# A change to a kernel

A Trainium2 kernel in raw Bass. Each change is traced through the code before it is run; then its result is given, and at the end why.

## The inputs

From the reference program:

~~~python
D_MODEL = 1024
BATCH = 1
SEQ = 1024
DEPTH = 1
DEC_BATCH = 8
DEC_SEQ = 8
PAST_LEN = 2048
PAGE_SIZE = 128
MIX_WIDTH = D_MODEL
DA_WIDTH = MIX_WIDTH // 2
DA_HEAD_DIM = 64
DA_HEADS = DA_WIDTH // (2 * DA_HEAD_DIM)
HG_WIDTH = MIX_WIDTH - DA_WIDTH
HG_EXPAND = 128
HG_HEADS = HG_WIDTH // HG_EXPAND
HG_DV = HG_WIDTH // HG_HEADS
HG_CHUNK = 64
Q_BLOCK = 128
N_GROUPS = 4
EXPERTS_PER_GROUP = 4
N_EXPERTS = N_GROUPS * EXPERTS_PER_GROUP
TOP_K_INNER = 2
EXPERT_FF = D_MODEL // 4
IN_COLS = 3 * DA_WIDTH + 4 * HG_WIDTH
EPS = 1e-6
NEG_INF = -1e30
kernel_name = "hymba_diffattn_hgrn2_hiermoe_step"
~~~

The reference program's inputs, by name, type and shape:

~~~text
x_prompt: float32 [1, 1024, 1024]
x_sample: float32 [8, 8, 1024]
cache_k: float32 [1, 160, 128, 4, 128]
cache_v: float32 [1, 160, 128, 4, 128]
state_hgrn: float32 [1, 8, 4, 128, 128]
page_table: int32 [8, 16]
norm1_w: float32 [1, 1024]
w_in: float32 [1, 1024, 3584]
q_norm_w: float32 [1, 64]
k_norm_w: float32 [1, 64]
lambda_q1: float32 [1, 64]
lambda_k1: float32 [1, 64]
lambda_q2: float32 [1, 64]
lambda_k2: float32 [1, 64]
subln_w: float32 [1, 128]
hg_lb: float32 [2, 512]
hg_norm_w: float32 [1, 128]
w_out: float32 [1, 1024, 1024]
norm2_w: float32 [1, 1024]
w_router_grp: float32 [1, 1024, 4]
b_router_grp: float32 [1, 4]
w_router_exp: float32 [1, 1024, 16]
b_router_exp: float32 [1, 16]
w_gate: float32 [1, 16, 1024, 256]
w_up: float32 [1, 16, 1024, 256]
w_down: float32 [1, 16, 256, 1024]
~~~

## The kernel

This version passes the check below. Parts that the changes do not touch are left out, as marked.

~~~python
from contextlib import ExitStack
import concourse.bass as bass
from concourse import mybir
F32 = mybir.dt.float32
F32R = mybir.dt.float32r
I32 = mybir.dt.int32
U8 = mybir.dt.uint8
ALU = mybir.AluOpType
ACT = mybir.ActivationFunctionType
AX = mybir.AxisListType
D = 1024
KD = D // 128
SEQ = 1024
NT = SEQ // 128
DB, DS = 8, 8
NS = DB * DS
TOK = SEQ + NS
TILES = NT + 1
GROUPS = [(0, 384), (384, 384), (768, 320)]
HEADS = 4
PAGE = 128
PAGES = 16
PG = 4
NPG = PAGES // PG
NE, NG, EG = 16, 4, 4
FF = 256
TOP = 2
# ... lines 28 to 34 stand in the diff
NEG = -1e30
LAM_INIT = 0.2
# ... lines 37 to 40 left out
class Steps:
    def __init__(self, eng, sem):
        self.eng, self.sem, self.n, self.turn, self.per = eng, sem, 0, 0, 0
# ... lines 44 to 46 left out
    def wait(self):
        self.eng.wait_ge(self.sem, self.turn * self.per + self.n)
    def begin(self, turn, per):
        self.turn, self.per, self.start = turn, per, self.n
# ... lines 51 to 53 left out
        self.turn, self.per = 0, 0
# ... lines 55 to 58 left out
def build(nc, a, out):
    with ExitStack() as ctx:
        m = Named()
# ... lines 62 to 69 stand in the diff
        m.qw = sb("qw", [128, 1])
        m.kw = sb("kw", [128, 1])
        m.subw = sb("subw", [128, 1])
        m.hgw = sb("hgw", [128, 1])
        m.coef = sb("coef", [128, 2])
        m.lb = sb("lb", [128, HEADS])
# ... lines 76 to 88 stand in the diff
                m.xl = early.enter_context(nc.sbuf_tensor("xl", [128, KD, TOK], F32R))
                norm_phase(nc, a, m)
# ... lines 91 to 94 left out
        with ExitStack() as late:
            sb = lambda n, s, dt=F32: late.enter_context(nc.sbuf_tensor(n, s, dt))
            m.ring = sb("ring", [128, RING * (UP + DOWN)])
            m.slot_from = sb("slot_from", [128, SLOTS], I32)
            m.slot_to = sb("slot_to", [128, SLOTS], I32)
            m.slot_w = sb("slot_w", [128, SLOTS])
            m.tile_expert = sb("tile_expert", [1, SLOTS], I32)
            m.tile_ring = sb("tile_ring", [1, SLOTS], I32)
            m.cum = sb("cum", [1, NE], I32)
            m.expert_in = [late.enter_context(nc.semaphore(f"expert_in{r}")) for r in range(RING)]
            mix_phase(nc, a, m)
            moe_phase(nc, a, out, m)
def scope(nc, ctx):
    sb = lambda n, s, dt=F32: ctx.enter_context(nc.sbuf_tensor(n, s, dt))
    made = []
    def sem(n):
        made.append(ctx.enter_context(nc.semaphore(n)))
        return made[-1]
    sem.made = made
    return sb, sem
# ... lines 115 to 121 stand in the diff
    wu_d = a.w_up[0, :, :, :].rearrange("e (k p) f -> e p k f", p=128)
    wd_d = a.w_down[0, :, :, :].rearrange("e (k p) n -> e p k n", p=128)
    sp.dma_start(up[:, :, 0:FF], wg_d[e, :, :, :]).then_inc(m.expert_in[r], 16)
    sp.dma_start(up[:, :, FF:2 * FF], wu_d[e, :, :, :]).then_inc(m.expert_in[r], 16)
    sp.dma_start(down, wd_d[e, :, :, :]).then_inc(m.expert_in[r], 16)
def column(v, n):
    return v.rearrange("(p o) -> p o", o=1)
def norm_phase(nc, a, m):
    with ExitStack() as ctx:
        sb, sem = scope(nc, ctx)
        xb = sb("n_xb", [128, 2, D])
# ... lines 133 to 142 left out
        hs = sb("n_hs", [128, HEADS])
        x_in = [sem("n_x_in0"), sem("n_x_in1")]
        w_in = sem("n_w_in")
# ... lines 146 to 169 left out
        def _(pool):
# ... lines 171 to 176 left out
            step(pool.affine_select(out=m.ident[:, :], in_=m.ident[:, :], compare_op=ALU.not_equal, fill=1.0,
                                    base=0, pattern=[[-1, 128]], channel_multiplier=1))
            step(pool.affine_select(out=m.causal[:, :], in_=m.causal[:, :], compare_op=ALU.is_ge, fill=NEG,
                                    base=0, pattern=[[-1, 128]], channel_multiplier=1))
# ... lines 181 to 185 left out
            pool.sem_inc(split, 2)
            def rest(t, u, n):
                pool.wait_ge(rounded, t + 1)
                tok = bass.ds(t * 128, n)
                pool.tensor_tensor(m.xl[:, :, tok], xt[:, u, :, 0:n], m.xh[:, :, tok], ALU.subtract).then_inc(split, 1)
# ... lines 191 to 197 left out
        def _(sp):
            def load(t, u, free):
# ... lines 200 to 203 left out
                sp.dma_start(xb[0:n, u, :], src).then_inc(x_in[u], 16)
            load(0, 0, None)
            load(1, 1, None)
            with nc.allow_non_contiguous_dma("small weight vectors"):
                for dst, src in SMALL:
                    sp.dma_start(dst, src).then_inc(w_in, 16)
# ... lines 210 to 214 left out
        def _(act):
            step = Steps(act, act_step)
            def scale_tile(t, u, n, turn):
                act.wait_ge(x_in[u], turn * 16 + 16)
# ... lines 219 to 226 left out
                act.activation(xs[0:n, u, :], xb[0:n, u, :], ACT.Copy, scale=rs[0:n, u:u + 1]).then_inc(xs_ready, 1)
# ... lines 228 to 260 left out
        def _(dve):
            step = Steps(dve, dve_step)
            dve.wait_ge(w_in, 16 * len(SMALL))
# ... lines 264 to 274 left out
            dve.sem_inc(small, 1)
# ... lines 276 to 299 left out
def proj_phase(nc, a, out, m):
# ... lines 301 to 304 left out
    with ExitStack() as ctx:
        sb, sem = scope(nc, ctx)
# ... lines 307 to 311 left out
        w_in = [sem("p_w_in0"), sem("p_w_in1")]
# ... lines 313 to 416 left out
def attention_phase(nc, a, out, m):
# ... lines 418 to 420 left out
    with ExitStack() as ctx:
        sb, sem = scope(nc, ctx)
# ... lines 423 to 437 left out
        w_in, w_rounded, w_ready = sem("a_w_in"), sem("a_w_rounded"), sem("a_w_ready")
        z_done, z_read, z_left = sem("a_z_done"), sem("a_z_read"), sem("a_z_left")
        pool_gate = sem("a_pool_gate")
        half_read = sem("a_half_read")
        v_in = sem("a_v_in")
# ... lines 443 to 452 left out
        a_ready, at_done, at_ready, av_done = sem("a_a_ready"), sem("a_at_done"), sem("a_at_ready"), sem("a_av_done")
# ... lines 454 to 705 left out
def hgrn_phase(nc, a, out, m):
# ... lines 707 to 713 left out
    with ExitStack() as ctx:
        sb, sem = scope(nc, ctx)
# ... lines 716 to 734 left out
        v_in, vblk_in, s_in = ([sem(f"h_{n}{u}") for u in range(2)] for n in ("v_in", "vblk_in", "s_in"))
# ... lines 736 to 750 left out
        def halves(t, lv):
# ... lines 752 to 1035 left out
        def _(dve):
# ... lines 1037 to 1044 left out
            def cumulate(h):
# ... lines 1046 to 1050 left out
                dve.tensor_tensor_scan(b[:, :], keep[:, :], lf[:, :], 0.0, ALU.mult, ALU.add).then_inc(b_ready, 1)
            def with_keys(h):
                dve.wait_ge(b_ready, h + 1)
                dve.wait_ge(lnk_ready, h + 1)
                dve.tensor_tensor(bk[:, :], b[:, :], bk[:, :], ALU.subtract).then_inc(bk_ready, 1)
# ... lines 1056 to 1063 left out
            def subs(h, lv):
# ... lines 1065 to 1071 left out
                dve.tensor_tensor(xo, bo, br, ALU.subtract).then_inc(sub_done, 1)
# ... lines 1073 to 1092 left out
            def states(h):
# ... lines 1094 to 1097 left out
                for t in range(NT):
# ... lines 1099 to 1103 left out
                    dve.scalar_tensor_tensor(S[:, t + 1, :], S[:, t, :], eB[:, u, t:t + 1], p, ALU.mult, ALU.add).then_inc(s_step, 1)
            def sample_states(h):
                u = h % 2
                dve.wait_ge(s_in[u], (h // 2 + 1) * 16)
                for n in range(DB):
# ... lines 1109 to 1111 left out
                    dve.scalar_tensor_tensor(Sn[:, n, :], Ss[:, u, n, :], eB[:, u, NT + n:NT + n + 1], p,
                                             ALU.mult, ALU.add).then_inc(sn_step, 1)
# ... lines 1114 to 1164 left out
def decode_phase(nc, a, out, m):
    KEYS = PAGES * PAGE
    KR = 3
    with ExitStack() as ctx:
        sb, sem = scope(nc, ctx)
        pt = sb("d_pt", [1, DB * PAGES], I32)
        K = sb("d_K", [128, KR, PG, 512])
        V = sb("d_V", [128, 2, PAGES, 512])
        Vn = sb("d_Vn", [DS, 2, 512])
# ... lines 1174 to 1196 left out
        pt_in, q4_in = sem("d_pt_in"), sem("d_q4_in")
        k_in = [sem(f"d_k_in{n}") for n in range(KR)]
        v_in = [sem(f"d_v_in{n}") for n in range(2 * NPG)]
        vn_in = [sem("d_vn_in0"), sem("d_vn_in1")]
# ... lines 1201 to 1203 left out
        group_done, av_done, acc_ready, picked, o_ready = (sem(f"d_{n}") for n in (
            "group_done", "av_done", "acc_ready", "picked", "o_ready"))
        o_squared, o_meaned, o_read, ro_ready = (sem(f"d_{n}") for n in ("o_squared", "o_meaned", "o_read", "ro_ready"))
        iota_done, setup_step, dve_step = sem("d_iota_done"), sem("d_setup_step"), sem("d_dve_step")
        block = ctx.enter_context(nc.Block())
        flat = m.ps[:, :, :].rearrange("p b n -> p (b n)")
        kc = a.cache_k[0, :, :, :, :].rearrange("n p h e -> n p (h e)")
# ... lines 1211 to 1216 stand in the diff
            for q in range(4):
# ... lines 1218 to 1251 stand in the diff
            pool.memset(pat1[:, :], 0.0).then_inc(iota_done, 1)
            pool.iota(pr[:, :], [[0, 1]], base=0, channel_multiplier=1).then_inc(iota_done, 1)
            pool.iota(tk[:, :], [[1, DS]], base=0, channel_multiplier=0).then_inc(iota_done, 1)
            pool.wait_ge(iota_done, 4)
            for p, base in ((pat0, 0), (pat1, -DS)):
# ... lines 1257 to 1262 stand in the diff
                pe.wait_ge(kt_ready, b * NPG + NPG)
                if b:
# ... lines 1265 to 1287 left out
            def transpose_new(b):
                if b:
                    pe.wait_ge(o_ready, b)
                pe.transpose(PT_NEW, P[:, b % 2, KEYS:KEYS + DS], m.ident[:, :]).then_inc(new_done, 1)
            def values(b, g):
                n = b * NPG + g
                pe.wait_ge(pt_ready, n + 1)
                pe.wait_ge(v_in[b % 2 * NPG + g], (b // 2 + 1) * PG * 16)
# ... lines 1296 to 1302 left out
                ins.then_inc(group_done, 1)
            def new_values(b):
                pe.wait_ge(new_read, b + 1)
                pe.wait_ge(vn_in[b % 2], (b // 2 + 1) * 16)
# ... lines 1307 to 1309 left out
                ins.then_inc(av_done, 1)
# ... lines 1311 to 1337 left out
        def _(act):
            load_ln_exp(nc, act)
            def map_out(b, g):
                n = b * NPG + g
                act.wait_ge(pt_done, n + 1)
                if n >= 2:
                    act.wait_ge(group_done, n - 1)
                act.activation(PT[:, n % 2, :], m.ps[:, 5 + n % 2, :], ACT.Copy).then_inc(pt_ready, 1)
            def exps(b):
                act.wait_ge(max_ready, b + 1)
                if b >= 2:
                    act.wait_ge(pt_done, (b - 1) * NPG)
# ... lines 1350 to 1363 left out
            act.wait_ge(o_ready, DB)
# ... lines 1365 to 1369 left out
            act.activation(ro[:, :, :], ro[:, :, :], ACT.Exp, scale=-0.5).then_inc(ro_ready, 1)
        @block.vector
        def _(dve):
            setup = Steps(dve, setup_step)
            step = Steps(dve, dve_step)
            def keys(b, g):
                n = b * NPG + g
                dve.wait_ge(k_in[n % KR], (n // KR + 1) * PG * 16)
# ... lines 1378 to 1380 left out
                dve.transpose(KT[:, :, g * PG:g * PG + PG, :], i).then_inc(kt_ready, 1)
            def maximum(b):
# ... lines 1383 to 1385 left out
                dve.sem_inc(new_scores_read, 1)
# ... lines 1387 to 1390 left out
            def sums(b):
# ... lines 1392 to 1398 left out
                if b:
                    dve.wait_ge(av_done, b)
                dve.tensor_copy(PTn[:, :], PT_NEW).then_inc(new_read, 1)
            def collect(b):
                dve.wait_ge(av_done, b + 1)
# ... lines 1404 to 1433 left out
def mix_phase(nc, a, m):
    NR = NG + NE
    with ExitStack() as ctx:
        sb, sem = scope(nc, ctx)
        WS = 4
# ... lines 1439 to 1449 stand in the diff
        gm, gz, tm, v1, v2, w1, w2 = (sb(f"m_{n}", [128, TILES]) for n in ("gm", "gz", "tm", "v1", "v2", "w1", "w2"))
        t4, ohg, oh1, oh2, es, ge = (sb(f"m_{n}", [128, TILES, EG]) for n in ("t4", "ohg", "oh1", "oh2", "es", "ge"))
        t16 = sb("m_t16", [128, TILES, NG, EG])
        sel1, sel2, sel, pos = (sb(f"m_{n}", [128, TILES, NE]) for n in ("sel1", "sel2", "sel", "pos"))
        pre = sb("m_pre", [128, TILES + 1, NE])
        before = sb("m_before", [128, 128])
        valid = sb("m_valid", [128, TILES])
# ... lines 1457 to 1463 stand in the diff
        posi, posr, poss = (sb(f"m_{n}", [128, TOP, TILES], I32) for n in ("posi", "posr", "poss"))
        empty = sb("m_empty", [128, SLOTS])
        one16 = sb("m_one16", [128, NE])
        cnt, tl, cumf, base = (sb(f"m_{n}", [128, NE]) for n in ("cnt", "tl", "cumf", "base"))
        cnti, tli = sb("m_cnti", [128, NE], I32), sb("m_tli", [128, NE], I32)
        posf = sb("m_posf", [128, 2, TILES])
# ... lines 1470 to 1475 stand in the diff
        gate = sem("m_gate")
        w_rounded, w_split, mix_rounded, mix_split = (sem(f"m_{n}") for n in (
# ... lines 1478 to 1483 left out
        y_stored, spare_stored = [sem("m_y_stored0"), sem("m_y_stored1")], sem("m_spare_stored")
# ... lines 1485 to 1491 left out
        def _(sp):
            def load_x(t):
                u, n = t % 2, rows(t)
                src = xp[t, :, :] if t < NT else a.x_sample.rearrange("b t d -> (b t) d")
                sp.dma_start(xb[0:n, u, :], src).then_inc(x_in[u], 16)
            def store(t):
                u, n = t % 2, rows(t)
# ... lines 1499 to 1505 stand in the diff
                if k >= WS:
                    sp.wait_ge(w_split, k - WS + 1)
# ... lines 1508 to 1511 left out
            with nc.allow_non_contiguous_dma("small router weights"):
                sp.dma_start(wr[:, :, 0:NG], wrg).then_inc(wr_in, 16)
# ... lines 1514 to 1528 stand in the diff
                sp.wait_ge(stored[1], 16 * (TILES // 2))
        @block.gpsimd
        def _(pool):
            step = Steps(pool, pool_step)
            def do(ins):
                step(ins)
                step.wait()
            def split_mix(t):
                u, n = t % 2, rows(t)
                if t >= 2:
                    pool.wait_ge(mixed, 2 * (t - 1))
                    pool.sem_inc(gate, 1)
                pool.tensor_copy(mh[:, u, :, 0:n], m.mixT[:, :, cols(t)]).then_inc(mix_rounded, 1)
                pool.wait_ge(mix_rounded, t + 1)
                pool.tensor_tensor(ml[:, u, :, 0:n], m.mixT[:, :, cols(t)], mh[:, u, :, 0:n], ALU.subtract).then_inc(mix_split, 1)
# ... lines 1544 to 1549 left out
            do(pool.affine_select(out=before[:, :], in_=before[:, :], compare_op=ALU.is_ge, fill=1.0,
                                  base=0, pattern=[[-1, 128]], channel_multiplier=1))
            do(pool.memset(valid[:, :], 1.0))
            do(pool.memset(valid[NS:128, NT:TILES], 0.0))
            do(pool.memset(pre[:, 0, :], 0.0))
# ... lines 1555 to 1561 stand in the diff
            for j in range(TOP):
                do(pool.memset(value[NS:128, j, NT, 0:1], 0.0))
            for t in range(2, TILES):
                split_mix(t)
        POOL_ALL = EG + 7 + 2 * TOP + 4 - 1
        @block.tensor
        def _(pe):
# ... lines 1569 to 1602 left out
            def count():
# ... lines 1604 to 1606 left out
                pe.matmul(m.ps[:, 1, 0:TILES * NE], m.ones[:, :], s, start=True, stop=True).then_inc(counted, 1)
# ... lines 1608 to 1623 left out
        def _(act):
            load_ln_exp(nc, act)
            for k in range(KD):
                act.wait_ge(wo_in[k % WS], (k // WS + 1) * 16)
                act.activation(woh[:, k, :], wst[:, k % WS, :], ACT.Copy).then_inc(w_rounded, 1)
            step = Steps(act, act_step)
            for t in range(TILES):
# ... lines 1631 to 1641 left out
                act.activation(hs[0:n, u, :], xb[0:n, u, :], ACT.Copy, scale=ss[0:n, u:u + 1]).then_inc(hs_ready, 1)
# ... lines 1643 to 1647 left out
        def _(dve):
            step = Steps(dve, dve_step)
            def add_x(t):
                u, n = t % 2, rows(t)
                dve.wait_ge(x_in[u], (t // 2 + 1) * 16)
                for b in range(2):
                    dve.wait_ge(mixed, 2 * t + b + 1)
                    c = slice(b * 512, b * 512 + 512)
                    dve.tensor_tensor(xb[0:n, u, c], m.ps[0:n, 2 * u + b, :], xb[0:n, u, c], ALU.add).then_inc(h_ready, 1)
            for k in range(KD):
                dve.wait_ge(w_rounded, k + 1)
                dve.tensor_tensor(wol[:, k, :], wst[:, k % WS, :], woh[:, k, :], ALU.subtract).then_inc(w_split, 1)
            dve.wait_ge(pool_step, POOL_ALL)
            add_x(0)
            for t in range(TILES):
# ... lines 1663 to 1665 left out
                for b in range(2):
                    dve.wait_ge(transposed, 2 * t + b + 1)
                    i = m.ps[:, 4 + b, :].rearrange("p (c n) -> p c n", c=4)[:, :, 0:n]
                    wn = m.n2w[:, 4 * b:4 * b + 4].unsqueeze(2).to_broadcast([128, 4, n])
                    dve.tensor_tensor(xT[:, u, 4 * b:4 * b + 4, 0:n], i, wn, ALU.mult).then_inc(evacuated, 1)
# ... lines 1671 to 1673 left out
                dve.tensor_tensor(LG[0:n, t, :], m.ps[0:n, 6 + u, 0:NR], br[0:n, :], ALU.add).then_inc(logits, 1)
            dve.wait_ge(logits, TILES)
            wide = lambda x: x[:, :].unsqueeze(2).to_broadcast([128, TILES, EG])
            def do(ins):
                step(ins)
                step.wait()
# ... lines 1680 to 1688 left out
            dve.sem_inc(shifted, 1)
# ... lines 1690 to 1699 left out
            dve.sem_inc(v_diff, 1)
            dve.wait_ge(exp2_done, 1)
            do(dve.tensor_scalar(w1[:, :], w2[:, :], 1.0, None, ALU.add))
            do(dve.reciprocal(w1[:, :], w1[:, :]))
            do(dve.tensor_tensor(w1[:, :], w1[:, :], gz[:, :], ALU.mult))
            do(dve.tensor_tensor(w2[:, :], w2[:, :], w1[:, :], ALU.mult))
            for j, w in enumerate((w1, w2)):
# ... lines 1707 to 1713 stand in the diff
            dve.sem_inc(sel_ready, 1)
            dve.wait_ge(counted, 1)
            for t in range(TILES):
                do(dve.scalar_tensor_tensor(pre[:, t + 1, :], m.ps[:, 1, t * NE:t * NE + NE], 128.0, pre[:, t, :],
# ... lines 1718 to 1724 stand in the diff
            do(dve.tensor_tensor(pos[:, :, :], m.ps[:, 0, 0:TILES * NE].rearrange("p (t e) -> p t e", e=NE),
                                 pre[:, 0:TILES, :], ALU.add))
            do(dve.tensor_tensor(pos[:, :, :], pos[:, :, :], base[:, :].unsqueeze(1).to_broadcast([128, TILES, NE]), ALU.add))
            for n, s in enumerate((sel1, sel2)):
# ... lines 1729 to 1733 left out
            for j in range(TOP):
# ... lines 1735 to 1742 left out
                dve.sem_inc(placed, 1)
            do(dve.tensor_copy(m.cum[:, :], cumf[0:1, :]))
            do(dve.tensor_tensor(over[:, :, :], tilef[:, :].unsqueeze(2).to_broadcast([1, SLOTS, NE]),
                                 cumf[0:1, :].unsqueeze(1).to_broadcast([1, SLOTS, NE]), ALU.is_ge))
# ... lines 1747 to 1871 stand in the diff
                    for k in range(KD):
                        ins = pe.matmul(m.ps[:, 2 + u, :], xgT[:, u, k, :], up_k[:, bass.ds(r * KD + k, 1), :].squeeze(1),
                                        start=(k == 0), stop=(k == KD - 1))
                    ins.then_inc(up_done, 1)
# ... lines 1876 to 1889 stand in the diff
                    for b in range(2):
                        for f in range(FC):
                            ins = pe.matmul(m.ps[:, 6 + b, :], hT[:, u, f * 128:f * 128 + 128],
                                            down_w[:, bass.ds(r * FC + f, 1), b * 512:b * 512 + 512].squeeze(1),
                                            start=(f == 0), stop=(f == FC - 1))
                        ins.then_inc(tile_done if b else down_done, 1)
                def nothing():
                    for b in range(2):
                        pe.matmul(m.ps[:, 6 + b, 0:EG], hT[:, u, 0:128], down_w[:, 0, 0:EG],
# ... lines 1899 to 1993 stand in the diff
_OUTS = [("y_prompt", (1, SEQ, D)), ("y_sample", (DB, DS, D)), ("k_prompt", (1, 1, SEQ, HEADS, 128)),
         ("v_prompt", (1, 1, SEQ, HEADS, 128)), ("hgrn_prompt", (1, 1, HEADS, 128, 128)),
         ("k_sample", (1, DB, DS, HEADS, 128)), ("v_sample", (1, DB, DS, HEADS, 128)),
         ("hgrn_sample", (1, DB, HEADS, 128, 128))]
# ... lines 1998 to 2007 left out
    for name, shape in _OUTS:
# ... lines 2009 to 2012 left out
~~~

## The check

Each version is built for the chip and then run in the instruction-level simulator with its race detector on. The run must end, and the outputs must be finite and agree with the reference within bounds. A version can fail by a data race, a semaphore race, a deadlock, NaN or inf, wrong values, a read of memory that it has not written, or a refusal by the build. The simulator fills memory that was never written with NaN and refuses most reads of bytes that still belong to an earlier tile.

## Change 1, to the kernel above

~~~diff
--- before.py
+++ after.py
@@ -28,7 +28,7 @@
 FC = FF // 128
 UP, DOWN = KD * 2 * FF, FC * D
 SLOTS = (TOP * 1088 - NE) // 128 + NE
-RING = 2
+RING = 3
 LEVELS = 7
 SAMPLE_LEVELS = 3
 EPS = 1e-6
@@ -62,8 +62,6 @@
         sb = lambda n, s, dt=F32: ctx.enter_context(nc.sbuf_tensor(n, s, dt))
         m.ident = sb("ident", [128, 128])
         m.ones = sb("ones", [128, 128])
-        m.halves = sb("halves", [128, 128])
-        m.causal = sb("causal", [128, 128])
         m.eps = sb("eps", [128, 1])
         m.n1w = sb("n1w", [128, KD])
         m.n2w = sb("n2w", [128, KD])
@@ -76,13 +74,15 @@
         m.lb1 = sb("lb1", [128, HEADS])
         m.mixT = sb("mixT", [128, KD, TOK])
         m.hn_rows = nc.dram_tensor("hn_rows", (TOK, D), F32, kind="Internal").ap()
-        m.y_rows = nc.dram_tensor("y_rows", (TOK + 128, D), F32, kind="Internal").ap()
+        m.y_rows = nc.dram_tensor("y_rows", (TOK + 256, D), F32, kind="Internal").ap()
         m.zT = nc.dram_tensor("zT", (3, HEADS, 128, TOK), F32, kind="Internal").ap()
         m.zi = nc.dram_tensor("zi", (HEADS, TOK, 128), F32, kind="Internal").ap()
         m.ps = ctx.enter_context(nc.psum_tensor("ps", [128, 8, 512], F32))
         m.z_stored, m.v_stored = (ctx.enter_context(nc.semaphore(n)) for n in ("z_stored", "v_stored"))
         with ExitStack() as middle:
             m.qbd = middle.enter_context(nc.sbuf_tensor("qbd", [128, HEADS, DB, 32], F32))
+            m.halves = middle.enter_context(nc.sbuf_tensor("halves", [128, 128], F32))
+            m.causal = middle.enter_context(nc.sbuf_tensor("causal", [128, 128], F32))
             m.kS = middle.enter_context(nc.sbuf_tensor("kS", [128, HEADS, NS], F32))
             with ExitStack() as early:
                 m.xh = early.enter_context(nc.sbuf_tensor("xh", [128, KD, TOK], F32R))
@@ -115,7 +115,8 @@
 def load_ln_exp(nc, act):
     act.add_instruction(mybir.InstLoadActFuncSet(name=nc.get_next_instruction_name(), engine=mybir.EngineType.Activation,
                                                  act_func_set_id=LN_EXP_SET, ins=[], outs=[]))
-def load_expert(sp, a, m, e, r):
+def load_expert(sp, a, m, n):
+    e, r = n % NG * EG + n // NG, n % RING
     up = m.ring[:, r * UP:r * UP + UP].rearrange("p (k f) -> p k f", k=KD)
     down = m.ring[:, RING * UP + r * DOWN:RING * UP + r * DOWN + DOWN].rearrange("p (f n) -> p f n", f=FC)
     wg_d = a.w_gate[0, :, :, :].rearrange("e (k p) f -> e p k f", p=128)
@@ -1211,6 +1212,11 @@
         vc = a.cache_v[0, :, :, :, :].rearrange("n p h e -> n p (h e)")
         S_NEW, PT_NEW, OT = m.ps[:, 4, 0:DS], m.ps[0:DS, 4, 128:256], m.ps[:, 4, 256:256 + HEADS * DS]
         ACC = m.ps[:, 7, 0:128]
+        def page_numbers(b, g, engine):
+            _, pages = nc.values_load_multi_w_load_instructions(
+                pt[0:1, b * PAGES + g * PG:b * PAGES + g * PG + PG], engines=[engine], min_val=0,
+                max_val=a.cache_k.shape[1] - 1)
+            return pages
         @block.sync
         def _(sp):
             sp.dma_start(pt[:, :], a.page_table.rearrange("(o b) n -> o (b n)", o=1)).then_inc(pt_in, 16)
@@ -1218,34 +1224,16 @@
                 for j in range(4):
                     sp.dma_start(q4[32 * q:32 * q + 32, j, :, :, :], m.qbd[32 * j:32 * j + 32, :, :, :]).then_inc(q4_in, 16)
             sp.wait_ge(pt_in, 16)
-            def page_numbers(b, g):
-                _, pages = nc.values_load_multi_w_load_instructions(
-                    pt[0:1, b * PAGES + g * PG:b * PAGES + g * PG + PG], engines=[mybir.EngineType.SP], min_val=0,
-                    max_val=a.cache_k.shape[1] - 1)
-                return pages
             def load_keys(b, g):
                 n = b * NPG + g
-                pages = page_numbers(b, g)
+                pages = page_numbers(b, g, mybir.EngineType.SP)
                 if n >= KR:
                     sp.wait_ge(kt_ready, n - KR + 1)
                 for j, page in enumerate(pages):
                     sp.dma_start(K[:, n % KR, j, :], kc[page, :, :]).then_inc(k_in[n % KR], 16)
-            def load_values(b, g):
-                pages = page_numbers(b, g)
-                if b >= 2:
-                    sp.wait_ge(group_done, (b - 2) * NPG + g + 1)
-                for j, page in enumerate(pages):
-                    sp.dma_start(V[:, b % 2, g * PG + j, :], vc[page, :, :]).then_inc(v_in[b % 2 * NPG + g], 16)
-            for g in range(NPG):
-                load_keys(0, g)
             for b in range(DB):
-                if b >= 2:
-                    sp.wait_ge(av_done, b - 1)
-                sp.dma_start(Vn[:, b % 2, :], out.v_sample[0, b, :, :, :].rearrange("t h e -> t (h e)")).then_inc(vn_in[b % 2], 16)
                 for g in range(NPG):
-                    load_values(b, g)
-                    if b + 1 < DB:
-                        load_keys(b + 1, g)
+                    load_keys(b, g)
         @block.gpsimd
         def _(pool):
             pool.memset(pat0[:, :], 0.0).then_inc(iota_done, 1)
@@ -1257,6 +1245,19 @@
                 v = p[:, :].rearrange("p (h t) -> p h t", h=HEADS)
                 pool.affine_select(out=v, in_=v, compare_op=ALU.not_equal, fill=1.0, base=base,
                                    pattern=[[-32, HEADS], [-1, DS]], channel_multiplier=1).then_inc(iota_done, 1)
+            pool.wait_ge(pt_in, 16)
+            def load_values(b, g):
+                pages = page_numbers(b, g, mybir.EngineType.Pool)
+                if b >= 2:
+                    pool.wait_ge(group_done, (b - 2) * NPG + g + 1)
+                for j, page in enumerate(pages):
+                    pool.dma_start(V[:, b % 2, g * PG + j, :], vc[page, :, :]).then_inc(v_in[b % 2 * NPG + g], 16)
+            for b in range(DB):
+                if b >= 2:
+                    pool.wait_ge(av_done, b - 1)
+                pool.dma_start(Vn[:, b % 2, :], out.v_sample[0, b, :, :, :].rearrange("t h e -> t (h e)")).then_inc(vn_in[b % 2], 16)
+                for g in range(NPG):
+                    load_values(b, g)
         @block.tensor
         def _(pe):
             def score(b):
@@ -1439,11 +1440,11 @@
         wst = m.ring[:, UP:2 * UP].rearrange("p (c n) -> p c n", c=WS)
         woh, wol = sb("m_woh", [128, KD, D], F32R), sb("m_wol", [128, KD, D], F32R)
         mh, ml = sb("m_mh", [128, 2, KD, 128], F32R), sb("m_ml", [128, 2, KD, 128], F32R)
-        xT = sb("m_xT", [128, 2, KD, 128])
+        xT = m.ring[:, RING * UP + 2 * DOWN:RING * UP + 3 * DOWN].rearrange("p (u k n) -> p u k n", u=2, k=KD)
         wr = sb("m_wr", [128, KD, NR])
         br = sb("m_br", [128, NR])
-        xb = sb("m_xb", [128, 2, D])
-        hs = sb("m_hs", [128, 2, D])
+        xb = m.ring[:, 2 * UP:2 * UP + 2 * D].rearrange("p (u d) -> p u d", u=2)
+        hs = m.ring[:, 2 * UP + 2 * D:2 * UP + 4 * D].rearrange("p (u d) -> p u d", u=2)
         ss = sb("m_ss", [128, 2])
         LG = sb("m_LG", [128, TILES, NR])
         place = sb("m_place", [128, TILES, EG])
@@ -1457,7 +1458,8 @@
         value = sb("m_value", [128, TOP, TILES, 2])
         within = sb("m_within", [128, 128], I32)
         slot = sb("m_slot", [128, SLOTS], I32)
-        nobody = sb("m_nobody", [128, 1])
+        nobody = sb("m_nobody", [128, (SLOTS + 1) // 2, 2])
+        someone = sb("m_someone", [128, SLOTS])
         row_of = (xT[:, :, :, :].rearrange("p u k n -> p (u k) n")[:, 0:TILES, :], sb("m_row_of", [128, TILES, 128]))
         slot_of = (xT[:, :, :, :].rearrange("p u k n -> p (u k n)")[:, TILES * 128:TILES * (128 + 2 * SLOTS)].rearrange(
             "p (t c s) -> p t c s", t=TILES, c=2), sb("m_slot_of", [128, TILES, 2, SLOTS]))
@@ -1470,6 +1472,7 @@
         tilef = sb("m_tilef", [1, SLOTS])
         over = sb("m_over", [1, SLOTS, NE])
         ef = sb("m_ef", [1, SLOTS])
+        third = sb("m_third", [1, SLOTS], I32)
         wo_in = [sem(f"m_wo_in{c}") for c in range(WS)]
         wr_in = sem("m_wr_in")
         x_in = [sem("m_x_in0"), sem("m_x_in1")]
@@ -1499,7 +1502,8 @@
                 sp.wait_ge(h_ready, 2 * t + 2)
                 sp.dma_start(m.y_rows[t * 128:t * 128 + n, :], xb[0:n, u, :]).then_inc(y_stored[u], 16)
                 if t == 0:
-                    sp.dma_start(m.y_rows[TOK:TOK + 128, :], xb[:, u, :]).then_inc(spare_stored, 16)
+                    for c in (TOK, TOK + 128):
+                        sp.dma_start(m.y_rows[c:c + 128, :], xb[:, u, :]).then_inc(spare_stored, 16)
                 sp.wait_ge(hs_ready, t + 1)
                 sp.dma_start(m.hn_rows[t * 128:t * 128 + n, :], hs[0:n, u, :]).then_inc(hn_stored[u], 16)
             for k in range(KD):
@@ -1514,15 +1518,15 @@
                 sp.dma_start(wr[:, :, NG:NR], wre).then_inc(wr_in, 16)
                 sp.dma_start(br[:, 0:NG], a.b_router_grp[0, :].partition_broadcast(128)).then_inc(wr_in, 16)
                 sp.dma_start(br[:, NG:NR], a.b_router_exp[0, :].partition_broadcast(128)).then_inc(wr_in, 16)
-            load_expert(sp, a, m, 0, 0)
+            load_expert(sp, a, m, 0)
             sp.wait_ge(w_split, KD)
-            load_expert(sp, a, m, 1, 1)
+            load_expert(sp, a, m, 1)
             for t in range(TILES):
                 store(t)
                 if t + 2 < TILES:
                     sp.wait_ge(y_stored[t % 2], (t // 2 + 1) * 16)
                     if t == 0:
-                        sp.wait_ge(spare_stored, 16)
+                        sp.wait_ge(spare_stored, 32)
                     load_x(t + 2)
             for stored in (y_stored, hn_stored):
                 sp.wait_ge(stored[0], 16 * (TILES // 2 + 1))
@@ -1555,7 +1559,8 @@
             do(pool.memset(one16[:, :], 1.0))
             do(pool.iota(within[:, :], [[1, 128]], base=0, channel_multiplier=0))
             do(pool.iota(slot[:, :], [[1, SLOTS]], base=0, channel_multiplier=0))
-            do(pool.iota(nobody[:, :], [[0, 1]], base=TOK + 1, channel_multiplier=1, allow_small_or_imprecise_dtypes=True))
+            do(pool.iota(nobody[:, :, :], [[0, (SLOTS + 1) // 2], [128, 2]], base=TOK + 1, channel_multiplier=1,
+                         allow_small_or_imprecise_dtypes=True))
             for j in range(TOP):
                 do(pool.iota(value[:, j, :, 0], [[128, TILES]], base=1, channel_multiplier=1, allow_small_or_imprecise_dtypes=True))
             do(pool.iota(tilef[:, :], [[1, SLOTS]], base=0, channel_multiplier=0, allow_small_or_imprecise_dtypes=True))
@@ -1707,7 +1712,7 @@
                 do(dve.tensor_tensor(value[:, j, :, 1], w[:, :], valid[:, :], ALU.mult))
             ohg4 = ohg[:, :, :].unsqueeze(3).to_broadcast([128, TILES, NG, EG])
             for s, oh in ((sel1, oh1), (sel2, oh2)):
-                do(dve.tensor_tensor(s[:, :, :].rearrange("p t (g e) -> p t g e", g=NG), ohg4,
+                do(dve.tensor_tensor(s[:, :, :].rearrange("p t (e g) -> p t g e", g=NG), ohg4,
                                      oh[:, :, :].unsqueeze(2).to_broadcast([128, TILES, NG, EG]), ALU.mult))
             do(dve.tensor_tensor(sel[:, :, :], sel1[:, :, :], sel2[:, :, :], ALU.add))
             do(dve.tensor_tensor(sel[:, :, :], sel[:, :, :], valid[:, :].unsqueeze(2).to_broadcast([128, TILES, NE]), ALU.mult))
@@ -1718,7 +1723,7 @@
                                             ALU.mult, ALU.add))
             do(dve.tensor_scalar(cnti[:, :], pre[:, TILES, :], 127.0, None, ALU.add))
             do(dve.tensor_scalar(tli[:, :], cnti[:, :], 7, None, ALU.logical_shift_right))
-            do(dve.tensor_copy(tl[:, :], tli[:, :]))
+            do(dve.tensor_scalar(tl[:, :], tli[:, :], 1.0, None, ALU.max))
             do(dve.tensor_tensor_scan(cumf[:, :], one16[:, :], tl[:, :], 0.0, ALU.mult, ALU.add))
             do(dve.tensor_tensor(base[:, :], cumf[:, :], tl[:, :], ALU.subtract))
             do(dve.tensor_scalar(base[:, :], base[:, :], 128.0, None, ALU.mult))
@@ -1747,125 +1752,101 @@
             do(dve.tensor_reduce(ef[:, :], over[:, :, :], AX.X, ALU.add))
             do(dve.tensor_scalar(ef[:, :], ef[:, :], float(NE - 1), None, ALU.min))
             do(dve.tensor_copy(m.tile_expert[:, :], ef[:, :]))
-            do(dve.tensor_scalar(m.tile_ring[:, :], m.tile_expert[:, :], RING - 1, None, ALU.bitwise_and))
+            do(dve.tensor_scalar(third[:, :], ef[:, :], 11.0, None, ALU.mult))
+            do(dve.tensor_scalar(third[:, :], third[:, :], 5, None, ALU.logical_shift_right))
+            do(dve.scalar_tensor_tensor(m.tile_ring[:, :], third[:, :], -3.0, ef[:, :], ALU.mult, ALU.add))
             dve.wait_ge(listed, 1)
             do(dve.tensor_scalar(m.slot_from[:, :], m.ps[:, 2, 0:SLOTS], 1.0, 0.0, ALU.subtract, ALU.max))
-            do(dve.tensor_scalar(empty[:, :], m.ps[:, 2, 0:SLOTS], 0.5, nobody[:, :], ALU.is_lt, ALU.mult))
-            do(dve.scalar_tensor_tensor(m.slot_to[:, :], empty[:, :], 1.0, m.ps[:, 2, 0:SLOTS], ALU.subtract, ALU.add))
+            do(dve.tensor_copy(someone[:, :], m.ps[:, 2, 0:SLOTS]))
+            do(dve.scalar_tensor_tensor(empty[:, :], someone[:, :], 0.5, nobody[:, :, :].rearrange("p a b -> p (a b)")[:, 0:SLOTS],
+                                        ALU.is_lt, ALU.mult))
+            do(dve.scalar_tensor_tensor(m.slot_to[:, :], empty[:, :], 1.0, someone[:, :], ALU.subtract, ALU.add))
             do(dve.tensor_copy(m.slot_w[:, :], m.ps[:, 2, SLOTS:2 * SLOTS]))
 def moe_phase(nc, a, out, m):
+    XR = 4
+    ALWAYS = TOP * TOK // 128
     with ExitStack() as ctx:
         sb, sem = scope(nc, ctx)
         up_w = m.ring[:, 0:RING * UP].rearrange("p (r k f) -> p r k f", r=RING, k=KD)
         down_w = m.ring[:, RING * UP:].rearrange("p (r f n) -> p (r f) n", r=RING, f=FC)
         up_k = m.ring[:, 0:RING * UP].rearrange("p (r f) -> p r f", f=2 * FF)
-        xg = sb("e_xg", [128, 2, D])
+        xg = sb("e_xg", [128, XR, D])
         xgT = sb("e_xgT", [128, 2, KD, 128])
         oE = sb("e_oE", [128, 2, D])
         hid = sb("e_hid", [128, 2, FF])
         sg = sb("e_sg", [128, 2, FF])
         hT = sb("e_hT", [128, 2, FF])
-        rows_from = sb("e_rows_from", [128, 2], I32)
-        rows_to = sb("e_rows_to", [128, 2], I32)
-        rows_w = sb("e_rows_w", [128, 2])
-        w_in = m.expert_in
         w_ready, tile_done = sem("e_w_ready"), sem("e_tile_done")
-        from_ready, to_ready = sem("e_from_ready"), sem("e_to_ready")
-        x_in, x_turned, xt_ready = [sem("e_x_in0"), sem("e_x_in1")], sem("e_x_turned"), sem("e_xt_ready")
+        x_in, x_turned, xt_ready = [sem(f"e_x_in{n}") for n in range(XR)], sem("e_x_turned"), sem("e_xt_ready")
         up_done, silu_done, hid_ready, h_turned, ht_ready = (sem(f"e_{n}") for n in (
             "up_done", "silu_done", "hid_ready", "h_turned", "ht_ready"))
         down_done, o_left, o_right = sem("e_down_done"), sem("e_o_left"), sem("e_o_right")
         o_added = [sem("e_o_added0"), sem("e_o_added1")]
-        pool_gate = sem("e_pool_gate")
         y_stored = sem("e_y_stored")
         block = ctx.enter_context(nc.Block())
         @block.sync
         def _(sp):
-            def landed(r, turn):
-                sp.wait_ge(w_in[r], turn * 48 + 48)
+            def landed(n):
+                sp.wait_ge(m.expert_in[n % RING], n // RING * 48 + 48)
                 sp.sem_inc(w_ready, 1)
-            def replace(e, r, turn):
-                tiles = sp.value_load(m.cum[0:1, bass.ds(e - RING, 1)], min_val=0, max_val=SLOTS)
-                sp.wait_ge(tile_done, tiles + 1)
-                load_expert(sp, a, m, e, r)
-                landed(r, turn)
-            landed(0, 0)
-            landed(1, 0)
-            with sp.Fori(1, NE // RING) as j:
-                for r in range(RING):
-                    replace(j * RING + r, r, j)
+            load_expert(sp, a, m, 2)
+            landed(0)
+            landed(1)
+            landed(2)
+            for n in range(RING, NE):
+                done = sp.value_load(m.cum[0:1, n - RING:n - RING + 1], min_val=0, max_val=SLOTS)
+                sp.wait_ge(tile_done, done + 1)
+                load_expert(sp, a, m, n)
+                landed(n)
             for u in range(2):
-                sp.wait_ge(o_added[u], SLOTS // 2 * 16)
+                sp.wait_ge(o_added[u], (SLOTS + 1 - u) // 2 * 16)
             for t in range(0, NT, 2):
                 sp.dma_start(out.y_prompt[0, t * 128:t * 128 + 256, :], m.y_rows[t * 128:t * 128 + 256, :]).then_inc(y_stored, 16)
             sp.dma_start(out.y_sample.rearrange("b t d -> (b t) d"), m.y_rows[SEQ:TOK, :]).then_inc(y_stored, 16)
             sp.wait_ge(y_stored, 16 * (NT // 2 + 1))
         @block.gpsimd
         def _(pool):
-            def gather(i, u, turn):
-                if turn is not None:
-                    pool.wait_ge(x_in[u], turn * 16)
-                    pool.wait_ge(x_turned, i - 1)
-                pool.tensor_copy(rows_from[:, u:u + 1], m.slot_from[:, bass.ds(i, 1)]).then_inc(from_ready, 1)
-                pool.wait_ge(from_ready, i + 1)
-                pool.sem_inc(pool_gate, 1)
-                pool.indirect_dma_start(xg[:, u, :], None, m.hn_rows,
-                                        bass.IndirectOffsetOnAxis(ap=rows_from[:, u:u + 1], axis=0)).then_inc(x_in[u], 16)
-            def columns(i, u):
-                pool.tensor_copy(rows_w[:, u:u + 1], m.slot_w[:, bass.ds(i, 1)])
-                pool.tensor_copy(rows_to[:, u:u + 1], m.slot_to[:, bass.ds(i, 1)]).then_inc(to_ready, 1)
-            def scatter(i, u, turn):
-                pool.wait_ge(to_ready, i + 1)
+            def gather(i):
+                if i >= XR:
+                    pool.wait_ge(x_turned, i - XR + 1)
+                pool.indirect_dma_start(xg[:, i % XR, :], None, m.hn_rows,
+                                        bass.IndirectOffsetOnAxis(ap=m.slot_from[:, i:i + 1], axis=0)).then_inc(x_in[i % XR], 16)
+            def scatter(i):
                 pool.wait_ge(o_left, i + 1)
                 pool.wait_ge(o_right, i + 1)
-                if u:
-                    pool.wait_ge(o_added[0], turn * 16 + 16)
-                elif turn is not None:
-                    pool.wait_ge(o_added[1], turn * 16)
-                pool.sem_inc(pool_gate, 1)
-                pool.indirect_dma_start(m.y_rows, bass.IndirectOffsetOnAxis(ap=rows_to[:, u:u + 1], axis=0),
-                                        oE[:, u, :], None, compute_op=ALU.add).then_inc(o_added[u], 16)
-            gather(0, 0, None)
-            gather(1, 1, None)
-            columns(0, 0)
-            columns(1, 1)
-            gather(2, 0, 1)
-            scatter(0, 0, None)
-            gather(3, 1, 1)
-            scatter(1, 1, 0)
-            with pool.Fori(1, SLOTS // 2 - 1) as j:
-                for u in range(2):
-                    columns(j * 2 + u, u)
-                    gather(j * 2 + u + 2, u, j + 1)
-                    scatter(j * 2 + u, u, j)
-            for u in range(2):
-                columns(SLOTS - 2 + u, u)
-                scatter(SLOTS - 2 + u, u, SLOTS // 2 - 1)
+                if i >= 2:
+                    pool.wait_ge(o_added[i % 2], i // 2 * 16)
+                pool.indirect_dma_start(m.y_rows, bass.IndirectOffsetOnAxis(ap=m.slot_to[:, i:i + 1], axis=0),
+                                        oE[:, i % 2, :], None, compute_op=ALU.add).then_inc(o_added[i % 2], 16)
+            for i in range(XR):
+                gather(i)
+            for i in range(SLOTS):
+                if i + XR < SLOTS:
+                    gather(i + XR)
+                scatter(i)
         @block.tensor
         def _(pe):
-            def turn_x(i, u, turn):
-                pe.wait_ge(x_in[u], turn * 16 + 16)
-                if not (isinstance(i, int) and i == 0):
+            used = pe.value_load(m.cum[0:1, NE - 1:NE], min_val=0, max_val=SLOTS)
+            def turn_x(i):
+                pe.wait_ge(x_in[i % XR], i // XR * 16 + 16)
+                if i:
                     pe.wait_ge(xt_ready, i)
                 for k in range(KD):
                     ins = pe.transpose(m.ps[:, k // 4, k % 4 * 128:k % 4 * 128 + 128],
-                                       xg[:, u, k * 128:k * 128 + 128], m.ident[:, :])
+                                       xg[:, i % XR, k * 128:k * 128 + 128], m.ident[:, :])
                 ins.then_inc(x_turned, 1)
-            used = pe.value_load(m.cum[0:1, NE - 1:NE], min_val=0, max_val=SLOTS)
             def if_used(i, full, nothing):
-                if isinstance(i, int) and i < TOP * TOK // 128:
+                if i < ALWAYS:
                     full()
                 else:
                     with pe.If(used > i):
                         full()
                     with pe.Else():
                         nothing()
-            def expert_of(i):
-                e = pe.value_load(m.tile_expert[0:1, bass.ds(i, 1)], min_val=0, max_val=NE - 1)
-                r = pe.value_load(m.tile_ring[0:1, bass.ds(i, 1)], min_val=0, max_val=RING - 1)
-                return e, r
-            def up(i, u):
-                e, r = expert_of(i)
+            def up(i):
+                u = i % 2
+                e = pe.value_load(m.tile_expert[0:1, i:i + 1], min_val=0, max_val=NE - 1)
+                r = pe.value_load(m.tile_ring[0:1, i:i + 1], min_val=0, max_val=RING - 1)
                 pe.wait_ge(xt_ready, i + 1)
                 pe.wait_ge(w_ready, e + 1)
                 def full():
@@ -1876,14 +1857,15 @@
                 def nothing():
                     pe.matmul(m.ps[:, 2 + u, 0:EG], xgT[:, u, 0, :], up_w[:, 0, 0, 0:EG], start=True, stop=True).then_inc(up_done, 1)
                 if_used(i, full, nothing)
-            def down(i, u):
-                r = pe.value_load(m.tile_ring[0:1, bass.ds(i, 1)], min_val=0, max_val=RING - 1)
+            def down(i):
+                u = i % 2
+                r = pe.value_load(m.tile_ring[0:1, i:i + 1], min_val=0, max_val=RING - 1)
                 pe.wait_ge(hid_ready, i + 1)
                 for f in range(FC):
                     ins = pe.transpose(m.ps[:, 4 + u, f * 128:f * 128 + 128], hid[:, u, f * 128:f * 128 + 128], m.ident[:, :])
                 ins.then_inc(h_turned, 1)
                 pe.wait_ge(ht_ready, i + 1)
-                if not (isinstance(i, int) and i == 0):
+                if i:
                     pe.wait_ge(o_left, i)
                     pe.wait_ge(o_right, i)
                 def full():
@@ -1899,95 +1881,59 @@
                                   start=True, stop=True).then_inc(tile_done if b else down_done, 1)
                 if_used(i, full, nothing)
             pe.sem_inc(tile_done, 1)
-            turn_x(0, 0, 0)
-            turn_x(1, 1, 0)
-            up(0, 0)
-            up(1, 1)
-            turn_x(2, 0, 1)
-            down(0, 0)
-            with pe.Fori(1, SLOTS // 2 - 1) as j:
-                turn_x(j * 2 + 1, 1, j)
-                up(j * 2, 0)
-                down(j * 2 - 1, 1)
-                turn_x(j * 2 + 2, 0, j + 1)
-                up(j * 2 + 1, 1)
-                down(j * 2, 0)
-            turn_x(SLOTS - 1, 1, SLOTS // 2 - 1)
-            up(SLOTS - 2, 0)
-            down(SLOTS - 3, 1)
-            up(SLOTS - 1, 1)
-            down(SLOTS - 2, 0)
-            down(SLOTS - 1, 1)
+            turn_x(0)
+            for i in range(SLOTS):
+                if i + 1 < SLOTS:
+                    turn_x(i + 1)
+                up(i)
+                if i:
+                    down(i - 1)
+            down(SLOTS - 1)
         @block.scalar
         def _(act):
-            def silu(i, u):
+            def silu(i):
                 act.wait_ge(up_done, i + 1)
-                act.activation(sg[:, u, :], m.ps[:, 2 + u, 0:FF], ACT.Silu).then_inc(silu_done, 1)
-            def rest(i, u, turn):
+                act.activation(sg[:, i % 2, :], m.ps[:, 2 + i % 2, 0:FF], ACT.Silu).then_inc(silu_done, 1)
+            def rest(i):
+                u = i % 2
                 act.wait_ge(h_turned, i + 1)
                 act.activation(hT[:, u, :], m.ps[:, 4 + u, 0:FF], ACT.Copy).then_inc(ht_ready, 1)
                 act.wait_ge(down_done, i + 1)
-                if not (isinstance(turn, int) and turn == 0):
-                    act.wait_ge(o_added[u], turn * 16)
-                act.wait_ge(to_ready, i + 1)
-                act.activation(oE[:, u, 0:512], m.ps[:, 6, :], ACT.Copy, scale=rows_w[:, u:u + 1]).then_inc(o_left, 1)
-            silu(0, 0)
-            silu(1, 1)
-            rest(0, 0, 0)
-            silu(2, 0)
-            rest(1, 1, 0)
-            silu(3, 1)
-            rest(2, 0, 1)
-            with act.Fori(2, SLOTS // 2) as j:
-                silu(j * 2, 0)
-                rest(j * 2 - 1, 1, j - 1)
-                silu(j * 2 + 1, 1)
-                rest(j * 2, 0, j)
-            rest(SLOTS - 1, 1, SLOTS // 2 - 1)
+                if i >= 2:
+                    act.wait_ge(o_added[u], i // 2 * 16)
+                act.activation(oE[:, u, 0:512], m.ps[:, 6, :], ACT.Copy, scale=m.slot_w[:, i:i + 1]).then_inc(o_left, 1)
+            for i in range(SLOTS):
+                silu(i)
+                if i:
+                    rest(i - 1)
+            rest(SLOTS - 1)
         @block.vector
         def _(dve):
-            def turn(i, u):
+            def turn(i):
+                dve.wait_ge(x_turned, i + 1)
                 for b in range(2):
-                    if b == 0:
-                        dve.wait_ge(x_turned, i + 1)
                     p = m.ps[:, b, :].rearrange("p (c n) -> p c n", c=4)
                     wn = m.n2w[:, 4 * b:4 * b + 4].unsqueeze(2).to_broadcast([128, 4, 128])
-                    ins = dve.tensor_tensor(xgT[:, u, 4 * b:4 * b + 4, :], p, wn, ALU.mult)
+                    ins = dve.tensor_tensor(xgT[:, i % 2, 4 * b:4 * b + 4, :], p, wn, ALU.mult)
                 ins.then_inc(xt_ready, 1)
-            def hidden(i, u):
+            def hidden(i):
+                u = i % 2
                 dve.wait_ge(silu_done, i + 1)
                 dve.tensor_tensor(hid[:, u, :], sg[:, u, :], m.ps[:, 2 + u, FF:2 * FF], ALU.mult).then_inc(hid_ready, 1)
-            def right(i, u, turn_):
+            def right(i):
+                u = i % 2
                 dve.wait_ge(tile_done, i + 2)
-                if not (isinstance(turn_, int) and turn_ == 0):
-                    dve.wait_ge(o_added[u], turn_ * 16)
-                dve.wait_ge(to_ready, i + 1)
-                dve.tensor_scalar(oE[:, u, 512:1024], m.ps[:, 7, :], rows_w[:, u:u + 1], None, ALU.mult).then_inc(o_right, 1)
-            turn(0, 0)
-            turn(1, 1)
-            hidden(0, 0)
-            hidden(1, 1)
-            turn(2, 0)
-            right(0, 0, 0)
-            turn(3, 1)
-            hidden(2, 0)
-            right(1, 1, 0)
-            turn(4, 0)
-            hidden(3, 1)
-            right(2, 0, 1)
-            with dve.Fori(2, SLOTS // 2 - 1) as j:
-                turn(j * 2 + 1, 1)
-                hidden(j * 2, 0)
-                right(j * 2 - 1, 1, j - 1)
-                turn(j * 2 + 2, 0)
-                hidden(j * 2 + 1, 1)
-                right(j * 2, 0, j)
-            turn(SLOTS - 1, 1)
-            hidden(SLOTS - 2, 0)
-            right(SLOTS - 3, 1, SLOTS // 2 - 2)
-            hidden(SLOTS - 1, 1)
-            right(SLOTS - 2, 0, SLOTS // 2 - 1)
-            right(SLOTS - 1, 1, SLOTS // 2 - 1)
+                if i >= 2:
+                    dve.wait_ge(o_added[u], i // 2 * 16)
+                dve.tensor_scalar(oE[:, u, 512:1024], m.ps[:, 7, :], m.slot_w[:, i:i + 1], None, ALU.mult).then_inc(o_right, 1)
+            turn(0)
+            for i in range(SLOTS):
+                if i + 1 < SLOTS:
+                    turn(i + 1)
+                hidden(i)
+                if i:
+                    right(i - 1)
+            right(SLOTS - 1)
 _INS = ["x_prompt", "x_sample", "cache_k", "cache_v", "state_hgrn", "page_table", "norm1_w", "w_in", "q_norm_w",
         "k_norm_w", "lambda_q1", "lambda_k1", "lambda_q2", "lambda_k2", "subln_w", "hg_lb", "hg_norm_w", "w_out",
         "norm2_w", "w_router_grp", "b_router_grp", "w_router_exp", "b_router_exp", "w_gate", "w_up", "w_down"]
~~~

### Trace

1. Hunks in order.
- `RING` 2→3.
- `halves` and `causal` move from `ctx` to `middle`.
- `y_rows` gains 128 rows.
- `load_expert` takes n and derives e and r.
- Decode: V and Vn loads move from sync to gpsimd.
- Mix: `xT`, `xb`, `hs` become ring views; `nobody` becomes [128,16,2]; `someone` and `third` are new; there are two spare stores; columns are ordered (e g); tiles per expert are at least 1; `tile_ring` is n mod 3.
- Moe: loops unrolled, `xg` has four slots, `rows_*`, `from_ready`, `to_ready` and `pool_gate` are gone, and a scatter waits on the scatter two back.

2. Constants. UP = 8·512 = 4096 and DOWN = 2048. SLOTS = 2160//128 + 16 = 32. The ring is 3·6144 = 18432 floats, 73728 bytes, up 24576. The removed `xT`, `xb` and `hs` are 8192 bytes each, 24576 together. Also gone from the late total are 1024 bytes of `halves` and `causal`; added are 124 (`nobody`), 128 (`someone`) and 128 (`third`). Mix ends about 644 bytes below the passing version. In `middle` the sum is unchanged. Moe grows by 8192 in `xg` but lacks the 65536 of `woh`/`wol`, so space closes.

3. Do the ring views collide in mix? `wst` is 4096..8191. `xb` is 8192..10239, `hs` 10240..12287, both in slot 2's up part. The down part starts at 12288: expert 0 there takes 12288..14335, expert 1 14336..16383, `xT` 16384..18431. Expert 0's up part is 0..4095. Expert 1 loads over `wst` only after `sp.wait_ge(w_split, KD)`. `slot_of` in `xT` ends at 9·192 = 1728 ≤ 2048. Expert 2 is loaded in the moe block, after mix has waited for `y_stored` and `hn_stored`. No overlap.

4. `halves` and `causal` are written in norm, inside `middle`. Printed mix and moe lines use neither; the attention bodies and some mix lines are left out.

5. Spare rows. Two stores raise `spare_stored` by 32, matched by `wait_ge(spare_stored, 32)` before xb slot 0 is refilled. `nobody` is TOK+1+p+128·(s mod 2). An empty slot gives `slot_to` = TOK+p+128·(s mod 2), at most TOK+255, inside TOK+256. All these rows hold finite x data.

6. Does a minimum of one tile overflow 32? With k empty experts the total is at most k + (2176 + 127(16−k))/128 = 32.875 + k/128, and k ≤ 15 keeps the integer total at 32. It fits.

7. `tile_ring`: third = (11·n)>>5. n=2: 22→0; 3: 33→1; 5: 55→1; 6: 66→2; 11: 121→3; 12: 132→4; 14: 154→4; 15: 165→5. Then −3·third + n is n mod 3 each time. `third` is int32 for the shift. Dynamic indices peak at 2·8+7 = 23 of 24 and 2·2+1 = 5 of 6.

8. Order. Column e·NG+g holds group g, expert e. `load_expert` fetches n%4·4 + n//4, the same weight index. The matching agrees.

9. Decode. `pool.wait_ge(pt_in, 16)` precedes Pool's register loads. b=0,1 load freely. At b=2, g=0 the wait is `group_done` ≥ 1, meaning batch 0 group 0 was consumed; that group had waited `v_in[0]` ≥ 64, so the next 64 increments cannot mix with the first. At b=7, g=3 the wait is 5·4+4 = 24, right for batch 5. Vn at b=2 waits `av_done` ≥ 1. Keys: n=3 waits `kt_ready` ≥ 1, and n=31 waits 29. Each semaphore is now raised by one issuing engine. Sync no longer waits on values, so no cycle arises. Vn and V are DRAM to SBUF without a cast, legal from Pool.

10. Gathers. i=0..3 need no wait. i=4 waits `x_turned` ≥ 1; `turn_x(0)` had waited `x_in[0]` ≥ 16, so slot and semaphore are both retired. i=31 waits 28, tile 27, also slot 3; PE expects 7·16+16 = 128 there. The removed `from_ready` guarded a copy that is gone; offsets now come from `m.slot_from`, complete before the block. The same holds for `slot_w` and `to_ready`.

11. Can PE, DVE and ACT block or overwrite? PE: tx0, tx1, up0, tx2, up1, down0, tx3, up2, down1. DVE: turn0, turn1, hidden0, turn2, hidden1, right0, turn3. ACT: silu0, silu1, rest0. `turn(2)` writes xgT[0] after tx2, behind up0 in PE's order; the Trainium skill's TensorE page says matmuls complete in program order. up2 overwrites bank 2 after `xt_ready` ≥ 3, from turn2, behind hidden0, which waited `silu_done` ≥ 1. down(i) writes banks 6 and 7 after `o_left` and `o_right` ≥ i. hid[u] is rewritten only after up(i), behind down(i−2). Bank 4+u is reused after `ht_ready` ≥ i at down(i−1). A middle trip, i=16, repeats this; the last is down(31) after hidden(31), and right(31) waits `tile_done` ≥ 33 = 1 + 32. No cycle.

12. Weights. Expert 3 loads after `tile_done` ≥ cum[0]+1, all tiles of expert 0. up(i) for expert e comes before down(i−1); cum[e−3] ≤ i−2, since e−2 and e−1 each own a tile, so only tiles up to i−3 are needed and no deadlock follows. Threshold for n=15: 5·48+48 = 288, the sixth load of slot 0. Tiles below ALWAYS = 17 are always used. An empty tile has e = 15 and waits `w_ready` 16, so `nothing` reads slot 0 after its last load.

13. Scatter is the sharpest place: `pool.wait_ge(o_added[i % 2], i // 2 * 16)` leaves i−1 in flight beside i. The DMA page of the Trainium skill warns that an accumulate beside another access of the same bytes loses data. Can both name one row? Same expert: each token appears once. Neighbouring experts n and n+1: the minimum of one tile forbids skipping, their groups n mod 4 differ, and a token's two experts lie in one group. Spare rows differ by slot parity. Scatter i−1 had waited on i−3, so only two are ever outstanding. Rows are disjoint. oE[u] is rewritten after `o_added[u]` ≥ i//2·16. The final waits are (32+1)//2·16 = 256 and 32//2·16 = 256, both exact.

14. `pool_gate` carried no wait in the printed code; its removal takes away no order. The deciding order is in `o_left`, `o_right` and `x_turned`.

15. Weighing. No count, slot or bound fails. The riskiest access is the pair of overlapping accumulating scatters into `y_rows`, closed by the "p t (e g)" order, the max with 1.0 and the parity in `nobody`. What remains is a race check that might treat a scatter as its whole tensor, and the unseen users of `causal` and `halves`. The forecast is a pass.

Verdict before the run: it passes the check (chance of passing: 80 in 100).

### Result

The version passed the check. It also gave the right result on a Trainium2 chip.

## Why change 1 passed

A near version produced NaN or inf:

~~~text
NonfiniteError: hn_rows has 22528 nan elements, 17.1875% of the runs that the gather moves
~~~

From that version to this one:

~~~diff
--- before.py
+++ after.py
@@ -1503,6 +1503,6 @@
                 sp.dma_start(m.y_rows[t * 128:t * 128 + n, :], xb[0:n, u, :]).then_inc(y_stored[u], 16)
                 if t == 0:
-                    for n in range(2):
-                        sp.dma_start(m.y_rows[TOK + n * 128:TOK + n * 128 + 128, :], xb[:, u, :]).then_inc(spare_stored, 16)
+                    for c in (TOK, TOK + 128):
+                        sp.dma_start(m.y_rows[c:c + 128, :], xb[:, u, :]).then_inc(spare_stored, 16)
                 sp.wait_ge(hs_ready, t + 1)
                 sp.dma_start(m.hn_rows[t * 128:t * 128 + n, :], hs[0:n, u, :]).then_inc(hn_stored[u], 16)
~~~

The easiest place to break is the doubled spare store inside `store(t)`. That function sets `u, n = t % 2, rows(t)`, and `n` is used again after the spare store, in `m.hn_rows[t * 128:t * 128 + n, :]` and `hs[0:n, u, :]`. The passing version loops with `for c in (TOK, TOK + 128)`, so `n` is still 128 at t = 0 and all 128 rows reach `hn_rows`.

The near version loops with `for n in range(2)`. Python keeps the last loop value, so `n` is 1 and only row 0 of tile 0 is stored; rows 1 to 127 stay unwritten. The DMA still raises `hn_stored`, so no wait notices. The message fits: 22528 elements are 22 rows of 1024, and 22 of a gather's 128 rows are 17.1875%. The rule is Python's name binding, read from the code, together with the stated NaN fill of unwritten memory. The near version on a chip is not run; it would likely gather old DRAM contents.

The overlapping scatters hold separately: the "p t (e g)" order, the `ALU.max` with 1.0 and the parity in `nobody` keep neighbouring slots on different rows.

The trace in hindsight. The forecast was right. Steps 12 and 13 close the ring reuse and the overlapping scatters correctly. No step asks whether `n` survives the new loop in `store`, which is where the near version broke; step 5 counts only the two increments and the row range. Step 5 is false in "All these rows hold finite x data": the store waits `h_ready` ≥ 2, so `xb` holds x plus the mixed product. Step 4 rested on left-out lines for users of `causal` and `halves`; the pass settles that doubt for the check, as it does step 15's doubt about how scatters are tracked.

To carry over. When a change adds a loop inside a helper, check that its loop variable does not rebind a size which later lines of the helper use. Semaphore counts do not reveal a shortened store, since the DMA still completes and increments.
